# A change to a kernel

A Trainium2 kernel in raw Bass. Each change is traced through the code before it is run; then its result is given, and at the end why.

## The inputs

From the reference program:

~~~python
D_MODEL = 1024
BATCH = 1
SEQ = 256
DEPTH = 2
CTX_LEN = 256
GRID_W = 64
N_BRANCH = 3
BRANCH_W = D_MODEL // 2
RET_HEADS = 4
RET_DK = BRANCH_W // RET_HEADS
DIFF_HEADS = 4
DIFF_DV = BRANCH_W // DIFF_HEADS
DIFF_DQK = DIFF_DV // 2
MLP_GROUPS = 4
MLP_GW = BRANCH_W // MLP_GROUPS
CHUNK = 128
RET_CHUNK = 128
Q_BLOCK = 128
ROPE_BASE = 10000.0
EPS = 1e-6
KV_SIZES = (BRANCH_W, BRANCH_W, BRANCH_W, BRANCH_W)
REST_SIZES = (BRANCH_W,) * 7 + (N_BRANCH * D_MODEL,)
IN_SIZES = KV_SIZES + REST_SIZES
KV_COLS = 4 * BRANCH_W
IN_COLS = KV_COLS + 7 * BRANCH_W + N_BRANCH * D_MODEL
HEAD_DIM = 64
SB_HEADS = 8
FOX_HEADS = 8
DSA_HEADS = 8
DSA_KV_HEADS = 2
DSA_GROUP = DSA_HEADS // DSA_KV_HEADS
IDX_HEADS = 4
IDX_DIM = 64
BRANCH_WIDTH = SB_HEADS * HEAD_DIM
D_FF = 4 * D_MODEL
ROPE_THETA = 500000.0
ROT_DIM = HEAD_DIM // 4
TOPK_MAX = 256
NORM_EPS = 1e-6
COL_TOTAL = sum(COL_SIZES)
COL_SPLITS = tuple(sum(COL_SIZES[:i + 1]) for i in range(len(COL_SIZES) - 1))
def setup_inputs(seed=0):
    out = dict(first_inputs(seed))
    for name, value in second_inputs(seed + 1).items():
        if name != "x":
            out[name + "_2"] = value
    return out
def setup_inputs(seed=0):
    import zlib
    import numpy as np
    out = dict(_drawn_inputs(seed))
    spreads = {}
    factors = {'diff_lambda_k': 4.013, 'g_mix_2': 2.68, 'g_final_2': 2.712}
    for name, (base, spread) in spreads.items():
        noise = np.random.default_rng([zlib.crc32(name.encode()), seed]).standard_normal(out[name].shape)
        drawn = base * np.exp(spread * noise) if base else spread * noise
        out[name] = jnp.asarray(drawn.astype(out[name].dtype))
    for name, factor in factors.items():
        out[name] = (out[name] * factor).astype(out[name].dtype)
    return out
~~~

## The kernel

This version passes the check below. Parts that the changes do not touch are left out, as marked.

~~~python
import math
from contextlib import ExitStack, contextmanager
import numpy as np
import concourse.bass as bass
from concourse import mybir
F32, F32R, BF16, I32 = mybir.dt.float32, mybir.dt.float32r, mybir.dt.bfloat16, mybir.dt.int32
ACT, ALU, AX = mybir.ActivationFunctionType, mybir.AluOpType, mybir.AxisListType
P = 128
D = 1024
S = 256
TT = S // P
KT = D // P
CH = 512
SLAB_K = 2
MODZ, MODW, MODN = 8, 3, 256
SLOTS = 4
DEPTH = 2
W = 512
EPS = 1e-6
NEG = -1e30
# ... lines 21 to 30 left out
QA, KA, VA, QB, KB, VB, FL, QC, KC, VC, QI, KI, WI, GL = np.cumsum(
    [0, W, W, W, W, W, W, NF, W, 128, 128, 256, 64, NI]).tolist()
IN2 = GL + 3 * D
RK, RV, DKc, DV, RQ, RG, DQ, DG, MU, MV, MG = (i * W for i in range(11))
# ... lines 35 to 37 left out
    def __call__(self, sem, n=1):
# ... lines 39 to 53 left out
def constants():
    p = np.arange(P)
    tok = np.arange(S, dtype=np.float32)
    rows, cols = (np.arange(S) // 64).astype(np.float32), (np.arange(S) % 64).astype(np.float32)
# ... lines 58 to 68 left out
    pick = np.zeros((2, 2, 32, 4, 2, 2), np.float32)
# ... lines 70 to 74 left out
        ident=np.eye(P, dtype=np.float32), pick=pick.reshape(P, -1), rope_r=angles(DK1), rope_d=angles(DH), reach=reach,
# ... lines 76 to 86 left out
    half = np.stack([np.eye(P), np.where(p[None, :] > p[:, None], NEG, 0),
                     np.where(p[:, None] >= p[None, :], NEG, 0)], axis=1).astype(np.float32)
    return parts, dist.reshape(P, -1), head.reshape(P, -1), half.reshape(P, -1)
def packs(inp, parts, half):
# ... lines 91 to 98 left out
    return dict(cond=cond, small=np.concatenate(small, axis=1), stage=np.concatenate(stage, axis=1),
                const=np.concatenate(list(parts.values()), axis=1), pos=by_part(inp["positions_2"][0]))
def build(nc, g, out):
    sizes = {k: v.shape[1] for k, v in constants()[0].items()}
    place = {"at": (nc.sbuf_base + 31) // 32 * 32}
    def sb_at(name, shape, dt, offset):
        return nc.alloc_sbuf_tensor_at(name, shape, dt, offset=offset)
    def sb(name, shape, dt=F32):
        size = int(np.prod(shape[1:])) * mybir.dt.size(dt)
        at = place["at"]
# ... lines 109 to 111 left out
    with ExitStack() as ctx:
        def sem(name):
            return ctx.enter_context(nc.semaphore(name))
# ... lines 115 to 119 left out
        zb = place["at"]
        z = sb("z", [P, TT, 11 * W])
        z2 = sb_at("z2", [P, TT, GL], F32, zb)
        y2 = sb_at("y2", [P, TT, D], F32, zb + 24576)
        modz = sb_at("modz", [P, MODZ, SLAB_K, CH], F32, zb)
# ... lines 125 to 131 stand in the diff
        hparts = sb("hparts", [P, 2, KT, S], F32R)
        hhi, hlo = hparts[:, 0], hparts[:, 1]
        tb = place["at"]
# ... lines 135 to 153 left out
        normed = sb_at("normed", [P, TT, D], F32, place["o"] + D * 4)
# ... lines 155 to 175 left out
        modT = sb("modT", [P, 2, KT, 2])
        wsT = sb("wsT", [P, 4, P])
        const = sb("const", [P, sum(sizes.values())])
        starts = np.cumsum([0, *sizes.values()]).tolist()
        cst = {k: const[:, at:at + n] for (k, n), at in zip(sizes.items(), starts)}
        half = sb("half", [P, 3, P], BF16)
        ident, later, every, upto = cst["ident"], cst["later"], cst["every"], cst["upto"]
# ... lines 183 to 185 left out
        pick = cst["pick"].rearrange("p (c a) -> p c a", a=2)
        modw = sb("modw", [P, MODW, SLAB_K, CH])
        modrow = sb_at("modrow", [P, MODN], F32, eb)
# ... lines 189 to 195 left out
        bmodT = small[:, sm_at[0]:sm_at[1]].rearrange("p (l k) -> p l k", l=DEPTH)
        gpreT = small[:, sm_at[1]:sm_at[2]].rearrange("p (l k) -> p l k", l=DEPTH)
# ... lines 198 to 231 left out
        g_banks = ctx.enter_context(nc.psum_tensor("G", [P, 4, CH], F32))
        a_banks = ctx.enter_context(nc.psum_tensor("A", [P, 4, CH], F32))
        G = [g_banks[:, i] for i in range(4)]
# ... lines 235 to 240 stand in the diff
        STATE_BANKS = {0: [A[3], A[1]], 2: [A[2], A[3]]}
# ... lines 242 to 248 left out
        cond_in, consts_in, params_in, ctx_in, x_in = (sem(n) for n in ("cond_in", "consts_in", "params_in", "ctx_in", "x_in"))
        ident_in, stage_in = sem("ident_in"), sem("stage_in")
        tables_in, gains_in, final_in = sem("tables_in"), sem("gains_in"), sem("final_in")
        modz_full = [sem(f"modz_full{i}") for i in range(MODZ)]
        modw_full = [sem(f"modw_full{i}") for i in range(MODW)]
        mod_used, mod_copied = sem("mod_used"), sem("mod_copied")
# ... lines 255 to 258 left out
        hi_ready, lo_ready, weights_used = sem("hi_ready"), sem("lo_ready"), sem("weights_used")
        eps_set = sem("eps_set")
        act_step, dve_step = sem("act_step"), sem("dve_step")
        silu_c = sem("silu_c")
        lg_exp, lg_ready, lam_dot, lam_exp = sem("lg_exp"), sem("lg_ready"), sem("lam_dot"), sem("lam_exp")
        ang_ready, sin_ready = sem("ang_ready"), sem("sin_ready")
# ... lines 265 to 271 stand in the diff
            "rms_ready", "norm_ready", "h_turned", "h_high", "h_split"))
# ... lines 273 to 276 left out
        rope_in, rope_done = sem("rope_in"), sem("rope_done")
# ... lines 278 to 301 left out
        N_CONST, N_STAGE, N_TABLE = 1, 2, (2, 3)
        N_FIRST = sizes["ident"] + sizes["pick"]
# ... lines 304 to 309 left out
        FIRST = [(FL, CH), (FL + CH, NARROW), (FL + CH + NARROW, NARROW)]
# ... lines 311 to 317 stand in the diff
        Y_HOMES = [RG, DG]
# ... lines 319 to 323 left out
        def _(sp):
            w = Tally(sp)
            def slab(mat, row, col, slot, n=CH):
                sp.wait_ge(lo_ready, w(lo_ready))
                src = mat[bass.ds(row, SLAB_K * P), bass.ds(col, n)].rearrange("(k p) n -> p k n", p=P)
                sp.dma_start(raw[:, slot, :, 0:n], src).then_inc(raw_full[slot], 16)
# ... lines 330 to 332 left out
            flat = {k: g[k].rearrange("l r n -> (l r) n") for k in (
# ... lines 334 to 336 left out
            def mod_slab():
                i = mods["n"]
# ... lines 339 to 344 stand in the diff
                    if i >= MODZ:
                        sp.wait_ge(mod_used, w(mod_used))
                    sp.dma_start(modz[:, i % MODZ], src).then_inc(modz_full[i % MODZ], 16)
                else:
                    if i >= 4 * SLOTS + MODW:
# ... lines 350 to 357 stand in the diff
                        slab(wb, row_b + (u % 3) * W + s * SLAB_K * P, (u // 3) * CH, 2 * (u % 2) + s)
                for s0 in (0, 2):
                    for n in range(D // CH):
                        for s in range(2):
# ... lines 362 to 368 stand in the diff
                                mod_slab()
                    for c in range(3 * D // CH):
                        chunk(flat["w_in"], l * D, MG + W + c * CH)
# ... lines 372 to 403 left out
        def _(pool):
# ... lines 405 to 420 left out
        def _(act):
            w = Tally(act)
            def link(ins):
                ins.then_inc(act_step, 1)
                act.wait_ge(act_step, w(act_step))
            def split(slot, n=CH):
                act.wait_ge(raw_full[slot], w(raw_full[slot], 16))
                act.activation(whi[:, slot, :, 0:n], raw[:, slot, :, 0:n], ACT.Copy).then_inc(hi_ready, 1)
# ... lines 429 to 434 left out
            def evacuate(p, dst, func, scale=None, n=CH, beside=None):
                split_chunk_but_last(n, beside)
                for t in range(TT):
                    act.wait_ge(projected, w(projected))
                    act.activation(dst[t], G[2 * p + t][:, 0:dst[t].shape[-1]], func, scale=1.0 if scale is None else scale[t])\
                       .then_inc(evacuated, 1)
                split(SLOTS - 1, n)
                if beside is not None:
                    beside(SLOTS - 1)
# ... lines 444 to 460 left out
            def columns(dst, c):
                return [dst[:, t, bass.ds(c, CH)] for t in range(TT)]
            def norm(src):
# ... lines 464 to 466 left out
                act.activation(rms[:, 0:TT], ss[:, 0:TT], ACT.Sqrt, bias=eps[:], scale=1.0 / D).then_inc(rms_ready, 1)
            def turned_high(scale, shift, banks=HB, quarters=range(4), high=h_pairs[0]):
                for q in quarters:
                    act.wait_ge(h_turned, w(h_turned))
                    for k in range(2 * q, 2 * q + 2):
                        part = banks[q][:, (k % 2) * S:(k % 2 + 1) * S]
                        if shift is None:
                            ins = act.activation(high[q][:, k % 2], part, ACT.Copy, scale=scale(k))
                        else:
                            ins = act.activation(high[q][:, k % 2], part, ACT.Identity, scale=scale(k), bias=shift(k))
# ... lines 477 to 483 stand in the diff
                    act.wait_ge(turned, w(turned))
                    act.activation(dst, A[n % 4][:, 0:dst.shape[-1]], ACT.Copy, scale=scale).then_inc(turned_copied, 1)
            def split_high(dsts, bank=0):
                for n, dst in enumerate(dsts, bank):
                    act.wait_ge(split_turned, w(split_turned))
                    act.activation(dst, A[n % 4][:], ACT.Copy).then_inc(split_hi, 1)
            def two_kt(buf, n=KT):
                return [buf[:, 2 * q:2 * q + 2, :].rearrange("p k s -> p (k s)") for q in range(n // 2)]
            def square_sum(src, t, n):
                part = ss[:, 2 * n + t:2 * n + t + 1]
                act.activation(junk[:, n * CH:(n + 1) * CH], src, ACT.Square, accum_out=part).then_inc(squared, 1)
                act.wait_ge(squared, w(squared))
                if n == 0:
                    act.activation(dev[:, t:t + 1], part, ACT.Identity, scale=1.0 / D, bias=eps[:]).then_inc(dev_ready, 1)
                else:
                    act.wait_ge(dev_ready, w(dev_ready))
                    act.activation(rms[:, t:t + 1], part, ACT.Sqrt, scale=1.0 / D, bias=dev[:, t:t + 1]).then_inc(rms_ready, 1)
            def branch(u):
                act.wait_ge(weights_used, w(weights_used))
# ... lines 503 to 513 left out
            def merge(more, in_first, final=False, beside=None, first=0, edge=None):
# ... lines 515 to 545 left out
                for n in range(D // CH):
                    act.wait_ge(weights_used, w(weights_used))
                    split(2 * n)
                    for t in range(TT):
                        act.wait_ge(projected, w(projected))
                        act.activation(oproj[:, t, n * CH:(n + 1) * CH], G[2 * n + t][:], ACT.Copy).then_inc(out_evacuated, 1)
                    split(2 * n + 1)
            act.dma_start(cx[:], g["ctx"][0].rearrange("(t p) d -> p t d", p=P)).then_inc(ctx_in, 16)
            act.dma_start(const[:, 0:N_FIRST], g["p_const"][:, 0:N_FIRST]).then_inc(ident_in, 16)
# ... lines 555 to 557 left out
            act.activation(cond[:, 8:].rearrange("p (k n) -> p k n", k=KT)[:, :, 0:2], cT[:], ACT.Silu).then_inc(silu_c, 1)
            def tables(l):
                at = 0
                for part in dist_parts[l]:
# ... lines 562 to 605 stand in the diff
                            ins = act.activation(reachv[:, a, d], lg[:, l, d], ACT.Exp,
# ... lines 607 to 610 left out
                def copy_heads(g):
                    act.wait_ge(turned, w(turned))
                    dst, scale = heads_dst[g]
                    act.activation(dst.rearrange("p h s -> p (h s)"), A[g % 2][:], ACT.Copy, scale=scale).then_inc(turned_copied, 1)
                def beside_rv(s):
                    copy_heads(s)
                def beside_dv(s):
# ... lines 618 to 626 stand in the diff
                    stream_high(3, (s,)) if s < SLOTS - 1 else None
                def beside_dq(s):
# ... lines 629 to 643 stand in the diff
                if n in (1, 2):
# ... lines 645 to 647 left out
                def copy_states():
                    for b, bank in enumerate(STATE_BANKS[n]):
                        act.wait_ge(state_sum, w(state_sum))
                        act.activation(state[:, 2 * b:2 * b + 2].rearrange("p h d n -> p (h d n)"), bank[:], ACT.Copy,
# ... lines 652 to 658 stand in the diff
                    act.dma_start(posi[:], g["p_pos"]).then_inc(stage_in, 16)
                    decays((2, 3), l)
                    act.wait_ge(consts_in, w(consts_in, 16 * N_CONST))
# ... lines 662 to 688 left out
                for h in range(H1):
                    for i in range(TT):
                        act.wait_ge(diff_max, w(diff_max))
                        for b in range(2):
                            ins = act.activation(e[:, i, b, 0:nk], A[2 * i + b][:, 0:nk], ACT.Exp,
                                                 bias=nmx[:, i, b:b + 1], accum_out=sums[:, i, b:b + 1])
# ... lines 695 to 768 left out
            def layer(l):
# ... lines 770 to 915 left out
                for t in range(TT):
                    for n in range(D // CH):
                        if t == TT - 1:
                            act.wait_ge(weights_used, w(weights_used))
# ... lines 920 to 923 left out
                    act.activation(x[:, t, 0:CH], frelu[:, t], ACT.Copy, scale=rstd[:, t:t + 1]).then_inc(out_scaled, 1)
# ... lines 925 to 927 left out
        def _(dve):
            w = Tally(dve)
            def link(ins):
                ins.then_inc(dve_step, 1)
                dve.wait_ge(dve_step, w(dve_step))
            def norm(src):
                dve.wait_ge(rms_ready, w(rms_ready))
                link(dve.reciprocal(rstd[:, 0:TT], rms[:, 0:TT]))
                for t in range(TT):
# ... lines 937 to 943 stand in the diff
                    high, low = pairs[0][q], pairs[1][q]
                    dve.wait_ge(h_high, w(h_high))
                    parts = [(k, banks[q][:, (k % 2) * S:(k % 2 + 1) * S]) for k in range(2 * q, 2 * q + 2)]
                    if shift is not None:
                        for k, part in parts:
                            ins = dve.tensor_scalar(part, part, scale(k), shift(k), ALU.mult, ALU.add)
                        link(ins)
                        both = banks[q].rearrange("p (k s) -> p k s", k=2)
                        ins = dve.tensor_tensor(low, both, high.bitcast(F32), ALU.subtract)
                    else:
                        for k, part in parts:
                            ins = dve.scalar_tensor_tensor(low[:, k % 2], part, scale(k), high[:, k % 2].bitcast(F32),
                                                           ALU.mult, ALU.subtract)
                    ins.then_inc(h_split, 1)
# ... lines 958 to 963 left out
            def mod_slab():
                i = mods["n"]
                mods["n"] += 1
                c, q = divmod(i, SLOTS)
                slot = (4 * SLOTS + i) % MODW
                dve.wait_ge(modw_full[slot], w(modw_full[slot], 16))
                for kk in range(SLAB_K):
                    k = q * SLAB_K + kk
                    part = modw[:, slot, kk]
                    for a, bank, kept in mod_accs(c):
                        row = cond[:, 8 + 32 * k + a:9 + 32 * k + a]
                        if k == 0:
                            ins = dve.tensor_scalar(bank[:], part, row, None, ALU.mult)
                        else:
                            ins = dve.scalar_tensor_tensor(kept if k == KT - 1 else bank[:], part, row, bank[:], ALU.mult, ALU.add)
                    if kk < SLAB_K - 1:
                        link(ins)
                ins.then_inc(modw_used, 1)
                dve.wait_ge(modw_used, w(modw_used))
# ... lines 983 to 985 left out
            def sum_rows(c):
                dve.wait_ge(rows_turned, w(rows_turned))
                for a, bank, _ in mod_accs(c):
                    ins = dve.tensor_reduce(modsum[:, c, :, a], bank[:].rearrange("p (j k) -> p j k", k=P), AX.X, ALU.add)
                ins.then_inc(rows_summed, 1)
                dve.wait_ge(rows_summed, w(rows_summed))
# ... lines 992 to 999 stand in the diff
                link(dve.tensor_tensor(modT[:].rearrange("p c k a -> p (c k) a"), rows,
                                       bmodT[:, l, 0:2 * KT].unsqueeze(2).to_broadcast([P, 2 * KT, 2]), ALU.add))
                return dve.scalar_tensor_tensor(modT[:, 1], modT[:, 1], 1.0, gpreT[:, l].unsqueeze(2).to_broadcast([P, KT, 2]),
                                                ALU.add, ALU.mult)
            def first_tile(l, b):
                dve.wait_ge(tile_turned, w(tile_turned))
                for q in range(2 * b, 2 * b + 2):
# ... lines 1007 to 1012 left out
                    ins.then_inc(h_split, 1)
            def second_tile_low(l):
                for q in range(4):
# ... lines 1016 to 1019 left out
                    ins.then_inc(h_split, 1)
# ... lines 1021 to 1124 left out
            def angles():
# ... lines 1126 to 1134 left out
                src = ang[:, 1]
                for c in turn:
                    link(dve.scalar_tensor_tensor(ang[:, 2], ang[:, 3], -c, src, ALU.mult, ALU.add))
                    src = ang[:, 2]
                link(dve.tensor_scalar(ang[:, 2], ang[:, 2], math.pi, -math.pi, ALU.min, ALU.max))
                link(dve.scalar_tensor_tensor(ang[:, 3], ang[:, 2], -1.0, ang[:, 2], ALU.mult, ALU.max))
                dve.tensor_scalar(ang[:, 3], ang[:, 3], -1.0, math.pi / 2, ALU.mult, ALU.add).then_inc(ang_ready, 1)
# ... lines 1142 to 1145 left out
            dve.memset(modsum[:], 0.0).then_inc(dve_step, 1)
# ... lines 1147 to 1163 stand in the diff
                if n == 3:
                    decays((1,), l)
                def state_values():
                    dve.wait_ge(reach_ready, w(reach_ready))
                    for h in range(H1):
                        for t in range(TT):
                            dst = e[:, h % 2, t, h // 2 * 2 * DK1:]
# ... lines 1171 to 1175 left out
                def state_values_from_bank():
                    homes = z[:, :, RQ:RQ + 4 * W].rearrange("p b (a n) -> p b a n", a=2)
                    dve.wait_ge(reach_ready, w(reach_ready))
                    for t in range(TT):
                        values = G[2 + t][:].rearrange("p (b a n) -> p b a n", b=2, a=2)
                        for d in range(2):
                            at = (t * 2 + d) * DK1
# ... lines 1183 to 1547 left out
        def _(pe):
            w = Tally(pe)
            def product(bank, hi, lo, slot, kk, n, first, last):
                pe.matmul(bank, hi, whi[:, slot, kk, 0:n], start=first, stop=False)
                pe.matmul(bank, hi, wlo[:, slot, kk, 0:n], start=False, stop=False)
                return pe.matmul(bank, lo, whi[:, slot, kk, 0:n], start=False, stop=last)
            def slab(banks, hi, lo, s, n=CH, tiles=TT, ready=projected, fresh=False, slot=None, free=None):
                pe.wait_ge(lo_ready, w(lo_ready))
                if fresh:
                    pe.wait_ge(h_split, w(h_split))
                for t in range(tiles):
                    if free is not None:
                        pe.wait_ge(free, w(free))
                    for kk in range(SLAB_K):
                        k = s * SLAB_K + kk
                        cols = slice(t * P, (t + 1) * P)
                        ins = product(banks[t][:, 0:n], hi[s][:, kk, cols], lo[s][:, kk, cols], s if slot is None else slot, kk, n,
                                      k == 0, k == KT - 1)
                    if s == SLOTS - 1:
                        ins.then_inc(ready, 1)
                if s < SLOTS - 1:
                    ins.then_inc(weights_used, 1)
# ... lines 1570 to 1599 left out
            def turn_tokens(src, banks, quarters):
                for q in quarters:
                    for b in range(2):
                        k = 2 * q + b
                        for t in range(TT):
                            ins = pe.transpose(banks[q][:, b * S + t * P:b * S + (t + 1) * P], src[:, t, k * P:(k + 1) * P], ident)
                    ins.then_inc(h_turned, 1)
# ... lines 1607 to 1620 left out
                def part(t, s):
                    for kk in range(SLAB_K):
                        k = s * SLAB_K + kk
                        cols = slice(t * P, (t + 1) * P)
                        ins = product(G[t][:], hhi[:, k, cols], hlo[:, k, cols], s, kk, CH, k == 0, k == KT - 1)
                    return ins
# ... lines 1627 to 1662 left out
            def close_by_token(banks, hi, lo, k0, ready, split_waits=False, turn=None):
                for t in range(TT):
                    for n in range(D // CH):
                        for s in range(2):
                            if t == 0:
                                pe.wait_ge(lo_ready, w(lo_ready))
# ... lines 1669 to 1675 left out
                            if s == 1:
                                ins.then_inc(ready, 1)
                            elif t == TT - 1:
                                ins.then_inc(weights_used, 1)
# ... lines 1680 to 1686 left out
            mods = {"n": 0}
# ... lines 1688 to 1707 stand in the diff
                    for j in range(CH // P):
                        ins = pe.transpose(A[2 + a][:, j * P:(j + 1) * P], modacc[:, a, j * P:(j + 1) * P], ident)
# ... lines 1710 to 1713 left out
            def branch(u):
                b = u % 3
                for s in range(2):
                    slot = 2 * (u % 2) + s
                    pe.wait_ge(lo_ready, w(lo_ready))
# ... lines 1719 to 1728 left out
                    if s == 0:
                        ins.then_inc(weights_used, 1)
            def merge(ready, y, gate=None, late_bank=False, first=0, edge=None, turn=None):
# ... lines 1732 to 1760 left out
                pe.wait_ge(norm_ready, w(norm_ready, TT))
                edge()
                for n in range(D // CH):
                    for s in range(2):
                        slab(G[2 * n:2 * n + 2], *h_pairs, 2 + s, ready=ready, slot=2 * n + s)
# ... lines 1766 to 1783 stand in the diff
                else:
                    pe.wait_ge(h_split, w(h_split))
                    turn_tokens(normed, HB_EDGE, (3,))
# ... lines 1787 to 1805 stand in the diff
                        for t in range(TT):
                            values = e[:, h % 2, t, h // 2 * 2 * DK1:(h // 2 + 1) * 2 * DK1] if full else z[:, h // 2, (RQ, DQ)[h % 2]:(RQ, DQ)[h % 2] + W].rearrange(
# ... lines 1808 to 1817 left out
                def head_group(g):
                    if g >= 2:
                        pe.wait_ge(turned_copied, w(turned_copied))
                    c = (RK, RQ, DKc, DQ)[g // 2]
                    turn_group(A[g % 2], [(c, g % 2 * 2), (c, g % 2 * 2 + 1)])
# ... lines 1823 to 1829 stand in the diff
                        for g in ((4,), (5,), (6, 7), ())[s]:
                            head_group(g)
                if n == 2:
# ... lines 1833 to 1835 left out
                    pe.wait_ge(evacuated, w(evacuated, TT))
# ... lines 1837 to 1850 stand in the diff
                        if s < SLOTS - 1:
                            turn_tokens(normed, HB_EDGE, (s,))
                    pe.wait_ge(turned_copied, w(turned_copied, 2))
                    continue
                elif is_x:
                    for c in range(4):
                        banks = G[2 * (c % 2):2 * (c % 2) + 2]
# ... lines 1858 to 1860 left out
                        for s in range(SLOTS):
# ... lines 1862 to 1864 left out
                                turn_rows(SLOTS)
# ... lines 1866 to 1872 stand in the diff
                            beside_values(c, s)
# ... lines 1874 to 1918 left out
                for h in range(H1):
# ... lines 1920 to 1942 left out
                    for t in range(TT):
# ... lines 1944 to 1948 left out
                        for b in range(nb):
                            val = cdv[:, b] if b < TT else z[:, b % TT, DV:DV + W]
                            ins = pe.matmul(G[t][:, 0:P], aT[:, t, b * P:(b + 1) * P], val[:, h * P:(h + 1) * P],
# ... lines 1952 to 1957 stand in the diff
                                        start=True, stop=True)
# ... lines 1959 to 1974 left out
            def layer(l):
                pe.sem_inc(evacuated, 2 * TT)
                pe.wait_ge(evacuated, w(evacuated, TT))
# ... lines 1978 to 2194 left out
def kernel(**inputs):
    import concourse.bacc as bacc
    from concourse.bass_utils import run_bass_kernel_spmd
    nc = bacc.Bacc("TRN2", target_bir_lowering=False, num_devices=1, dynamic_dma_scratch_size=1024)
# ... lines 2199 to 2204 stand in the diff
    out = nc.dram_tensor("result", (1, S, D), F32, kind="ExternalOutput").ap()
    build(nc, g, out)
    return run_bass_kernel_spmd(nc, [arrays], core_ids=[0]).results[0]["result"]
~~~

## The check

Each version is built for the chip and then run in the instruction-level simulator with its race detector on. The run must end, and the outputs must be finite and agree with the reference within bounds. A version can fail by a data race, a semaphore race, a deadlock, NaN or inf, wrong values, a read of memory that it has not written, or a refusal by the build. The simulator fills memory that was never written with NaN and refuses most reads of bytes that still belong to an earlier tile.

## Change 1, to the kernel above

~~~diff
--- before.py
+++ after.py
@@ -125,7 +125,6 @@
         dist_parts = [[sb_at("dist0", [P, 3, TT * S], F32, zb + 32768)],
                       [sb_at(f"dist1_{n}", [P, 2 - n, TT * S], F32, zb + at) for n, at in enumerate((16384, 38912))]]
         dists = [[part[:, a] for part in parts for a in range(part.shape[1])] for parts in dist_parts]
-        wsins = [sb_at(f"wsin{n}", [P, 4, P], F32, zb + at) for n, at in enumerate((40960, 20480))]
         gate_row = sb_at("gate_row", [P, D], F32, zb + 32768)
         frelu = sb_at("frelu", [P, TT, CH], F32, zb)
         gfin = sb_at("gfin", [P, D], F32, zb + 24576)
@@ -235,6 +234,7 @@
         A = [a_banks[:, i] for i in range(4)]
         HB = [A[2], A[3], G[2], G[3]]
         HB_EDGE = [A[2], A[3], A[2], A[3]]
+        HB_FIRST = [A[0], A[1], A[3], A[2]]
         HB_OUT = [A[0], A[1], A[2], A[3]]
         PAIR = [a_banks[:, 0:2], g_banks[:, 2:4]]
         OUT = [A[2], A[3]]
@@ -265,7 +265,6 @@
         projected, evacuated, out_projected, out_evacuated = (sem(n) for n in (
             "projected", "evacuated", "out_projected", "out_evacuated"))
         mod_turned, modT_ready = sem("mod_turned"), sem("modT_ready")
-        ws_turned, wsT_ready = sem("ws_turned"), sem("wsT_ready")
         decay_exp, decay_built, reach_ready = (sem(n) for n in (
             "decay_exp", "decay_built", "reach_ready"))
         rms_ready, norm_ready, h_turned, h_high, h_split = (sem(n) for n in (
@@ -311,7 +310,10 @@
         SECOND = [QA, KA, QB, KB, VA]
         BESIDE = {(2, 1): (0,), (2, 2): (1,), (3, 0): (2,), (3, 1): (3,), (3, 2): (4,), (3, 3): (5,),
                   (4, 0): (8, 9), (4, 1): (10, 11, 12), (4, 2): (6, 7)}
-        MOD_BESIDE = {0: (3, 6, 9, 12, 13, 15, 17, 22, 23, 25, 26, 30, 31, 32, 33, 35), 1: (3, 4, 5, 14, 17, 18, 22, 23),
+        MOD_ORDER = (0, 2, 1, 3)
+        HALVES = [[(c, s) for c in range(3) for s in part] for part in ((0, 1), (2, 3))]
+        MOD_FIRST = {(1, 1): 3, (2, 0): 1, (2, 1): 4, (0, 3): 1, (1, 3): 1, (2, 3): 1}
+        MOD_BESIDE = {0: (12, 13, 15, 17, 22, 23, 25, 26, 30, 31, 32, 33, 35), 1: (3, 4, 5, 14, 17, 18, 22, 23),
                       3: (3, 4, 5, 18, 19, 22, 23, 24)}
         LATE = [MV, RG, DG, MU, MG]
         GATE_HOMES = [RK, RQ, DKc, DQ, RV, DV]
@@ -339,6 +341,8 @@
                 mods["n"] += 1
                 l, r = divmod(i, 6 * SLOTS)
                 c, q = divmod(r, SLOTS)
+                if i < 4 * SLOTS:
+                    c = MOD_ORDER[c]
                 src = flat["w_mod"][l * D + q * SLAB_K * P:l * D + (q + 1) * SLAB_K * P, c * CH:(c + 1) * CH]
                 src = src.rearrange("(k p) n -> p k n", p=P)
                 if i < 4 * SLOTS:
@@ -350,8 +354,13 @@
                         sp.wait_ge(modw_used, w(modw_used))
                     sp.dma_start(modw[:, i % MODW], src).then_inc(modw_full[i % MODW], 16)
             sp.dma_start(cT[:].rearrange("p k a -> p (k a)"), g["p_cond"]).then_inc(cond_in, 16)
-            for _ in range(4 * SLOTS):
+            for _ in range(2 * SLOTS):
                 mod_slab()
+            def first_chunks():
+                for n, (c, s) in enumerate(HALVES[0] + HALVES[1]):
+                    slab(flat["w_in"], s * SLAB_K * P, (RK, RQ, DKc)[c], n % SLOTS)
+                    for _ in range(MOD_FIRST.get((c, s), 0)):
+                        mod_slab()
             def merge(wb, wo, row_b, row_o):
                 for u in range(6):
                     for s in range(2):
@@ -362,7 +371,11 @@
                             slab(wo, row_o + (s0 + s) * SLAB_K * P, n * CH, 2 * n + s)
             for n, (is_x, l, full) in enumerate(PASSES):
                 if full:
+                    if n == 0:
+                        first_chunks()
                     for c, col in enumerate([RK, RQ, DKc, DQ, RV, DV] + LATE):
+                        if n == 0 and c < 3:
+                            continue
                         for s in range(SLOTS):
                             slab(flat["w_in"], l * D + s * SLAB_K * P, col, s)
                             for _ in range(MOD_BESIDE[n].count(c * SLOTS + s)):
@@ -477,7 +490,7 @@
                     ins.then_inc(h_high, 1)
             def stream_high(n, quarters):
                 a = 0 if PASSES[n][0] else 1
-                turned_high(lambda k: modT[:, 1, k, a:a + 1], lambda k: modT[:, 0, k, a:a + 1], HB if n == 0 else HB_EDGE,
+                turned_high(lambda k: modT[:, 1, k, a:a + 1], lambda k: modT[:, 0, k, a:a + 1], HB_FIRST if n == 0 else HB_EDGE,
                             quarters, (h_ctx_pairs if n == 2 else h_pairs)[0])
             def copy_turned(dsts, scales):
                 for n, (dst, scale) in enumerate(zip(dsts, scales)):
@@ -562,44 +575,63 @@
                     n = part.shape[1] * TT * S
                     act.dma_start(part[:].rearrange("p a n -> p (a n)"), g["k_dist"][:, at:at + n]).then_inc(tables_in, 16)
                     at += n
-                act.dma_start(wsins[l][:], g["mlp_w_s"][l].rearrange("a i j -> i a j")).then_inc(tables_in, 16)
-            def mod_copy(bank, dst, chunks=2):
-                act.wait_ge(mod_used, w(mod_used, chunks * SLOTS))
-                act.activation(dst[:], bank[:, 0:MODN], ACT.Copy).then_inc(mod_copied, 1)
+                act.dma_start(wsT[:], g["mlp_w_s"][l].rearrange("a j i -> j a i")).then_inc(tables_in, 16)
+            def mod_copy():
+                act.wait_ge(mod_used, w(mod_used, 2 * SLOTS))
+                act.activation(modrow[:], A[2][:, 0:MODN], ACT.Copy).then_inc(mod_copied, 1)
+            def first_chunks():
+                mod_copy()
+                split(0)
+                act.wait_ge(modT_ready, w(modT_ready))
+                for q in range(2):
+                    stream_high(0, (q,))
+                    split(1 + q)
+                split(3)
+                for slot in range(2):
+                    act.wait_ge(weights_used, w(weights_used))
+                    split(slot)
+                for slot in range(2, 4):
+                    act.wait_ge(weights_used, w(weights_used))
+                    split(slot)
+                    if slot == 2:
+                        mod_copy()
+                act.dma_start(const[:, N_FIRST:], g["p_const"][:, N_FIRST:]).then_inc(consts_in, 16)
+                tables(0)
+                act.wait_ge(modT_ready, w(modT_ready))
+                for q in range(2):
+                    stream_high(0, (2 + q,))
+                    act.wait_ge(weights_used, w(weights_used))
+                    split(q)
+                for c, col in enumerate((RK, RQ, DKc)):
+                    act.wait_ge(weights_used, w(weights_used))
+                    split((2 * c + 2) % SLOTS)
+                    for t in range(TT):
+                        act.wait_ge(projected, w(projected))
+                        act.activation(z[:, t, col:col + W], (G[0:2], G[2:4], A[0:2])[c][t][:], ACT.Copy).then_inc(evacuated, 1)
+                    split((2 * c + 3) % SLOTS)
             for n, (is_x, l, full) in enumerate(PASSES):
                 if n == 0:
                     act.wait_ge(ctx_in, w(ctx_in, 16))
                     norm(cx)
                     act.wait_ge(lg_ready, w(lg_ready))
                     act.activation(lgt[:, 2], lgt[:, 1], ACT.Exp, scale=-1.0).then_inc(lg_exp, 1)
-                    mod_copy(G[0], modrow, 4)
-                    split(0)
-                    act.wait_ge(modT_ready, w(modT_ready))
-                    for s in range(1, SLOTS):
-                        stream_high(n, (s - 1,))
-                        split(s)
-                stream_high(n, ((3,), (2, 3), (2, 3), (3,))[n])
-                if n == 0:
-                    def later_tables(s):
-                        if s == 1:
-                            act.dma_start(const[:, N_FIRST:], g["p_const"][:, N_FIRST:]).then_inc(consts_in, 16)
-                            tables(0)
+                    first_chunks()
+                else:
+                    stream_high(n, (None, (2, 3), (2, 3), (3,))[n])
                 if n in (1, 2):
                     norm(oproj)
                 def decays(heads, l):
                     for h in heads:
                         if h >= 2:
                             act.wait_ge(decay_built, w(decay_built))
-                        if h == 1 and l == 0:
-                            act.wait_ge(wsT_ready, w(wsT_ready))
                         act.activation(A[1 - h % 2][:] if l == 0 else e[:, h % 2, 0], dists[l][0], ACT.Exp, scale=lg[:, l, 0, h:h + 1])
                         act.activation(e[:, h % 2, 1], dists[l][1], ACT.Exp, scale=lg[:, l, 1, h:h + 1]).then_inc(decay_exp, 1)
                 if is_x:
                     pass_by(0)
                     if n == 3:
                         decays((2, 3), l)
-                else:
-                    evacuate(0, columns(z, RK), ACT.Copy, beside=later_tables if n == 0 else None)
+                elif n == 2:
+                    evacuate(0, columns(z, RK), ACT.Copy)
                 def reach(l):
                     for a in range(4):
                         for d in range(2):
@@ -618,9 +650,7 @@
                     for g in ((4,), (5,), (6, 7), ())[s]:
                         copy_heads(g)
                 def beside_ctx_dv(s):
-                    if s == 0:
-                        copy_ws()
-                    elif s < SLOTS - 1:
+                    if 0 < s < SLOTS - 1:
                         act.wait_ge(turned, w(turned))
                         act.activation(cdkT[:, 2 * s - 2:2 * s].rearrange("p h s -> p (h s)"), A[2 - s][:], ACT.Copy)\
                            .then_inc(turned_copied, 1)
@@ -629,15 +659,12 @@
                     if s == SLOTS - 2:
                         act.wait_ge(decay_built, w(decay_built, 2))
                 ctx_values = [cdv[:, t] for t in range(TT)]
-                def copy_ws():
-                    act.wait_ge(ws_turned, w(ws_turned))
-                    act.activation(wsT[:].rearrange("p a i -> p (a i)"), A[0][:], ACT.Copy).then_inc(wsT_ready, 1)
                 if is_x:
                     pass_by(1)
-                else:
-                    evacuate(1, columns(z, RQ if full else RV), ACT.Copy)
+                elif n == 2:
+                    evacuate(1, columns(z, RV), ACT.Copy)
                 if n == 0:
-                    copy_ws()
+                    act.wait_ge(evacuated, 3 * TT)
                     act.wait_ge(lg_ready, w(lg_ready))
                     act.wait_ge(tables_in, w(tables_in, 16 * N_TABLE[l]))
                     decays((0, 1), l)
@@ -652,7 +679,7 @@
                                        scale=DK1 ** -0.5).then_inc(state_copied, 1)
                 if is_x:
                     pass_by(0)
-                else:
+                elif n == 2:
                     evacuate(0, columns(z, DKc), ACT.Copy)
                 if n == 0:
                     act.dma_start(stage[:], g["p_stage"]).then_inc(stage_in, 16)
@@ -937,7 +964,7 @@
                     dve.tensor_scalar(normed[:, t], src[:, t], rstd[:, t:t + 1], None, ALU.mult).then_inc(norm_ready, 1)
             def stream_low(n, quarters):
                 a = 0 if PASSES[n][0] else 1
-                turned_low(lambda k: modT[:, 1, k, a:a + 1], lambda k: modT[:, 0, k, a:a + 1], HB if n == 0 else HB_EDGE,
+                turned_low(lambda k: modT[:, 1, k, a:a + 1], lambda k: modT[:, 0, k, a:a + 1], HB_FIRST if n == 0 else HB_EDGE,
                            quarters, h_ctx_pairs if n == 2 else h_pairs)
             def turned_low(scale, shift, banks=HB, quarters=range(4), pairs=h_pairs):
                 for q in quarters:
@@ -992,8 +1019,15 @@
             def gate_rows(c, l):
                 link(dve.tensor_tensor(modG[:, l], mod_rows(c, 2), bmodT[:, l, 2 * KT:].unsqueeze(2).to_broadcast([P, KT, 2]), ALU.add))
                 return dve.tensor_tensor(modG[:, l], modG[:, l], gpostT[:, l].unsqueeze(2).to_broadcast([P, KT, 2]), ALU.mult)
-            def mod_ps(bank, n, at=0):
-                return bank[:, 2 * at:2 * (at + n)].rearrange("p (k a) -> p k a", a=2)
+            def first_shift_scale(half):
+                ks = slice(half * KT // 2, (half + 1) * KT // 2)
+                rows = A[2][:, MODN:MODN + 4 * KT].rearrange("p (c k a) -> p c k a", c=2, a=2)[:, :, ks]
+                bias = bmodT[:, 0, 0:2 * KT].rearrange("p (c k) -> p c k", c=2)[:, :, ks].unsqueeze(3).to_broadcast([P, 2, KT // 2, 2])
+                dve.wait_ge(mod_turned, w(mod_turned))
+                link(dve.tensor_tensor(modT[:, :, ks], rows, bias, ALU.add))
+                dve.scalar_tensor_tensor(modT[:, 1, ks], modT[:, 1, ks], 1.0, gpreT[:, 0, ks].unsqueeze(2).to_broadcast([P, KT // 2, 2]),
+                                         ALU.add, ALU.mult).then_inc(modT_ready, 1)
+                dve.wait_ge(modT_ready, w(modT_ready))
             def mod_rows(c, count):
                 return modsum[:, c:c + count].rearrange("p c j a -> p (c j) a")
             def shift_scale(rows, l):
@@ -1147,17 +1181,19 @@
             dve.wait_ge(dve_step, w(dve_step))
             for n, (is_x, l, full) in enumerate(PASSES):
                 if n == 0:
-                    dve.wait_ge(mod_turned, w(mod_turned))
-                    shift_scale(mod_ps(A[0], 2 * KT), l).then_inc(modT_ready, 1)
-                    dve.wait_ge(modT_ready, w(modT_ready))
+                    for half_k in range(2):
+                        first_shift_scale(half_k)
+                        stream_low(0, (2 * half_k, 2 * half_k + 1))
                 def decays(heads, l):
                     for h in heads:
                         dve.wait_ge(decay_exp, w(decay_exp))
                         both = A[1 - h % 2][:] if l == 0 else e[:, h % 2, 0]
                         link(dve.tensor_tensor(both, both, e[:, h % 2, 1], ALU.mult))
                         dve.tensor_tensor(decay[:, h], both, dists[l][2], ALU.mult).then_inc(decay_built, 1)
-                stream_low(n, (range(4), (2, 3), (2, 3), (3,))[n])
+                if n > 0:
+                    stream_low(n, (None, (2, 3), (2, 3), (3,))[n])
                 if n == 0:
+                    dve.wait_ge(h_split, SLOTS)
                     mod_slabs(4)
                 if n == 1:
                     residual(cx)
@@ -1688,20 +1724,59 @@
             def mod_slab(bank):
                 i = mods["n"]
                 mods["n"] += 1
-                c, q = divmod(i, SLOTS)
+                c, q = MOD_ORDER[i // SLOTS], i % SLOTS
                 pe.wait_ge(modz_full[i % MODZ], w(modz_full[i % MODZ], 16))
                 for h in range(2):
                     for kk in range(SLAB_K):
                         at = 32 * (2 * h + kk)
                         ins = pe.matmul(bank[at:at + 32, 0:MODN], cond[:, 8 + 32 * (q * SLAB_K + kk) - 2 * c:][:, 0:32],
-                                        modz[:, i % MODZ, kk, h * MODN:(h + 1) * MODN], start=i == 0,
-                                        stop=i == 4 * SLOTS - 1, skip_group_check=True)
+                                        modz[:, i % MODZ, kk, h * MODN:(h + 1) * MODN], start=i % (2 * SLOTS) == 0,
+                                        stop=i % (2 * SLOTS) == 2 * SLOTS - 1, skip_group_check=True)
                 ins.then_inc(mod_used, 1)
             def mod_turn(bank, src):
-                turned_rows = bank[:, 0:32].rearrange("p (c j a) -> p j c a", j=2, a=2)
+                turned_rows = bank[:, MODN:MODN + 4 * KT].rearrange("p (c j a) -> p j c a", j=2, a=2)
                 for j in range(2):
-                    ins = pe.matmul(turned_rows[:, j], src[:, j * P:(j + 1) * P], pick[:], start=True, stop=True)
+                    ins = pe.matmul(turned_rows[:, j], src[:, j * P:(j + 1) * P], pick[:], start=True, stop=True, skip_group_check=True)
                 ins.then_inc(mod_turned, 1)
+            def first_chunks():
+                def part(n, c, s, fresh=False):
+                    pe.wait_ge(lo_ready, w(lo_ready))
+                    if fresh:
+                        pe.wait_ge(h_split, w(h_split))
+                    banks = (G[0:2], G[2:4], A[0:2])[c]
+                    for t in range(TT):
+                        for kk in range(SLAB_K):
+                            k = s * SLAB_K + kk
+                            cols = slice(t * P, (t + 1) * P)
+                            ins = product(banks[t][:], hhi[:, k, cols], hlo[:, k, cols], n % SLOTS, kk, CH, k == 0, k == KT - 1)
+                        if s == SLOTS - 1:
+                            ins.then_inc(projected, 1)
+                    if s < SLOTS - 1:
+                        ins.then_inc(weights_used, 1)
+                pe.wait_ge(silu_c, w(silu_c))
+                for i in range(2 * SLOTS):
+                    if i == 5:
+                        pe.wait_ge(ident_in, w(ident_in, 16))
+                        pe.wait_ge(norm_ready, w(norm_ready, TT))
+                        turn_tokens(normed, HB_FIRST, (0, 1))
+                    mod_slab(A[2])
+                pe.wait_ge(mod_copied, w(mod_copied))
+                mod_turn(A[2], modrow)
+                for r in range(28):
+                    pe.transpose(A[3][:, r % 4 * P:(r % 4 + 1) * P], normed[:, 0, r % 8 * P:(r % 8 + 1) * P], ident)
+                for n, (c, s) in enumerate(HALVES[0]):
+                    part(n, c, s, c == 0)
+                    for _ in range((0, 0, 5, 3, 0, 0)[n]):
+                        mod_slab(A[2])
+                    if n == 3:
+                        turn_tokens(normed, HB_FIRST, (2,))
+                        pe.wait_ge(mod_copied, w(mod_copied))
+                        mod_turn(A[2], modrow)
+                    if n == 4:
+                        pe.wait_ge(modT_ready, w(modT_ready, 2))
+                        turn_tokens(normed, HB_FIRST, (3,))
+                for n, (c, s) in enumerate(HALVES[1]):
+                    part(n + len(HALVES[0]), c, s, c == 0)
             def turn_rows(used, rows=2):
                 pe.wait_ge(modw_used, w(modw_used, used))
                 for a in range(rows):
@@ -1766,18 +1841,7 @@
             pe.wait_ge(lo_ready, w(lo_ready, SLOTS))
             for n, (is_x, l, full) in enumerate(PASSES):
                 if n == 0:
-                    pe.wait_ge(silu_c, w(silu_c))
-                    for c in range(4):
-                        if c == 3:
-                            pe.wait_ge(ident_in, w(ident_in, 16))
-                            pe.wait_ge(norm_ready, w(norm_ready, TT))
-                            turn_tokens(normed, HB, range(4))
-                        for s in range(SLOTS):
-                            mod_slab(G[0])
-                    pe.wait_ge(mod_copied, w(mod_copied))
-                    mod_turn(A[0], modrow)
-                    for r in range(32):
-                        pe.transpose(A[1][:, r % 4 * P:(r % 4 + 1) * P], normed[:, 0, r % 8 * P:(r % 8 + 1) * P], ident)
+                    first_chunks()
                 elif n < 3:
                     pe.wait_ge(h_split, w(h_split, 2))
                     turn_tokens(normed, HB_EDGE, (2, 3))
@@ -1787,19 +1851,14 @@
                 if n < 3:
                     pe.sem_inc(evacuated, 2 * TT)
                 h = h_ctx_pairs if n == 2 else h_pairs
-                for c in range(2):
+                if n == 0:
+                    w(evacuated, 3 * TT)
+                for c in range(2 if n > 0 else 0):
                     if n in (1, 2):
                         pe.wait_ge(out_evacuated, w(out_evacuated, TT))
                     pe.wait_ge(evacuated, w(evacuated, TT))
                     for s in range(SLOTS):
-                        slab(G[2 * c:2 * c + 2], *h, s, fresh=c == 0 and (n == 0 or s >= 2), ready=rope_in if is_x else projected)
-                def turn_ws():
-                    pe.wait_ge(tables_in, w(tables_in, 16 * N_TABLE[l]))
-                    for b in range(4):
-                        ins = pe.transpose(A[0][:, b * P:(b + 1) * P], wsins[l][:, b], ident)
-                    ins.then_inc(ws_turned, 1)
-                if n == 0:
-                    turn_ws()
+                        slab(G[2 * c:2 * c + 2], *h, s, fresh=c == 0 and s >= 2, ready=rope_in if is_x else projected)
                 def sum_states():
                     for h in range(H1):
                         pe.wait_ge(state_v, w(state_v))
@@ -1823,7 +1882,6 @@
                 def beside_values(c, s):
                     if c == 2:
                         if s == 0 and n == 0:
-                            pe.wait_ge(wsT_ready, w(wsT_ready))
                             pe.wait_ge(decay_built, w(decay_built, H1))
                         head_group(s)
                     if c == 3:
@@ -1837,14 +1895,11 @@
                     for s in range(SLOTS):
                         slab(G[2:4], *h, s)
                         if s == 0:
-                            turn_ws()
                             pe.wait_ge(norm_ready, w(norm_ready, TT))
                             pe.wait_ge(state_copied, w(state_copied))
                         elif s < SLOTS - 1:
                             if s == 1:
                                 pe.wait_ge(state_copied, w(state_copied))
-                            else:
-                                pe.wait_ge(wsT_ready, w(wsT_ready))
                             turn_group(A[2 - s], [(DKc, 2 * s - 2), (DKc, 2 * s - 1)])
                             if s == 2:
                                 pe.wait_ge(h_split, w(h_split))
@@ -1866,7 +1921,7 @@
                             if n == 3 and (c, s) == (3, 2):
                                 turn_rows(2 * SLOTS)
                 else:
-                    for c in range(4):
+                    for c in range(1, 4):
                         pe.wait_ge(evacuated, w(evacuated, TT))
                         for s in range(SLOTS):
                             slab(G[2 * (c % 2):2 * (c % 2) + 2], *h_pairs, s)
@@ -1952,6 +2007,8 @@
                                             start=b == 0, stop=b == nb - 1)
                         ins.then_inc(diff_out, 1)
                 pe.wait_ge(mlp_vn, w(mlp_vn))
+                if n in (0, 3):
+                    pe.wait_ge(tables_in, w(tables_in, 16 * N_TABLE[l]))
                 for t in range(TT):
                     for b in range(4):
                         ins = pe.matmul(A[t][:, b * P:(b + 1) * P], wsT[:, b], z[:, t, MV + b * P:MV + (b + 1) * P],
@@ -2199,6 +2256,7 @@
     parts, dist, head, half = constants()
     inputs = {n: np.asarray(inputs[n]) for n in _INS}
     arrays = {n: inputs[n] for n in _LARGE} | {"k_dist": dist, "k_head": head}
+    arrays["mlp_w_s"] = inputs["mlp_w_s"].transpose(0, 1, 3, 2)
     arrays |= {"p_" + n: a for n, a in packs(inputs, parts, half).items()}
     arrays = {"in_" + n: np.ascontiguousarray(a) for n, a in arrays.items()}
     g = {n[3:]: nc.dram_tensor(n, a.shape, mybir.dt.from_np(a.dtype), kind="ExternalInput").ap() for n, a in arrays.items()}
~~~

### Trace

1. Hunks in order.
- `wsins` is removed. `HB_FIRST = [A0,A1,A3,A2]` is added. `ws_turned`/`wsT_ready` are removed. New tables are `MOD_ORDER`, `HALVES`, `MOD_FIRST` and a shorter `MOD_BESIDE[0]`.
- SP: 8 mod slabs first, then 12 weight slabs in half order with 11 mod slabs among them.
- ACT: `tables` loads `wsT` directly; `mod_copy` reads A[2] twice; `first_chunks` is new; `act.wait_ge(evacuated, 3 * TT)` is added; `copy_ws` goes.
- DVE: `first_shift_scale(half)`, `stream_low` in halves, `dve.wait_ge(h_split, SLOTS)`.
- PE: `mod_slab` uses groups of 8, `mod_turn` writes A[2][256:288], `first_chunks` and `w(evacuated, 3 * TT)` are new; `turn_ws` goes; a `tables_in` wait stands before the MLP product at n 0 and 3.
- Host: `mlp_w_s` is transposed.

2. Does `wsT` hold the same values? Before, partition i of `wsins` was transposed to partition j. The host now swaps i and j, and `"a j i -> j a i"` puts j on partitions. Same values. The first read follows `pe.wait_ge(tables_in, w(tables_in, 16 * N_TABLE[l]))`: 32 for l=0 (dist0 and wsT), 80 for l=1 (two dists and wsT). Both totals are full counts.

3. dist1 lies at zb+16384..20480, which is MU and MV of token tile 0, and at 38912..40960, MU of tile 1; z2 lies over the first of these too. The call to `tables(1)` is left out. The same call loads dist1 over bytes that the MLP branch needs, so its place must follow those reads.

4. SP mod count: 3+1+4+1+1+1 = 11, so i reaches 18; i=16..18 go to `modw`, and the removed positions 3, 6, 9 are those three. Slabs i=8..15 wait `mod_used` 1..8, all met by the first eight PE slabs. Weight slab 4 (slot 0) needs the low part of slab 0, whose split follows the first `mod_copy`. Slab 5 needs slab 1, split after `stream_high(0, (0,))`. PE wants mod slab 12 after part 2, and SP reaches it after slab 5. No cycle.

5. Mod arithmetic. Group 0 has c = 0 and 2, group 1 has c = 1 and 3. Start at i=0 and i=8 touches each quadrant once, and clears bits only. The turned columns are (chunk, h, j, a), so chunk 0 gives shift k 0..3 and chunk 2 scale k 0..3; `ks` for half 0 is 0:4. Half 1 takes k 4..7 from chunks 1 and 3. Correct.

6. Bank A[2] conflicts? PE's i=8 follows parts 0..2, and part 0 waited for `h_split` 1, which DVE gives after `first_shift_scale(0)`; ACT's copy is behind `mod_copied` 1. The second copy waits `mod_used` 16, and PE then waits `mod_copied` 2 before turning. Quarter 3 into A[2] waits `w(modT_ready, 2)`. The middle A[3] transposes are PE only. DVE's `mod_slabs` on A[2], A[3] follow `h_split` 4, hence after ACT's high reads. `modrow` is rewritten by ACT only after `modT_ready` 1, so the first turn has read it.

7. Banks A[0:2] for chunk DKc: parts 4 and 5 write them after `h_split` 2, so ACT and DVE are through with quarters 0 and 1. Ordered.

8. Slots and `weights_used`. ACT splits 0,1,2,3 freely, then slots 0..3 after parts 0..3, slots 0,1 after parts 4,5, slot 2 after part 6, slot 3 after `projected` of part 7. For c=1, parts 8 and 9 release slots 0 and 1; for c=2, parts 10 and 11 release slots 2 and 3. These last four hold DQ, which PE takes next. Matches.

9. modz against z: RK tile 0 covers zb..2048, modz slot 0. RK is evacuated after part 7, and PE's last mod slab follows part 3. Ordered. dist0 begins at 32768, where modz ends.

10. DVE operands: bias is [P,2,4,2] with a zero step, three free dimensions, and only one input is in PSUM. The `scalar_tensor_tensor` runs after `link`. It closes as far as printed; the Trainium skill names 3-D patterns for the two-tensor form.

11. `evacuated` on PE: `pe.sem_inc(evacuated, 2 * TT)` gives 4 after `first_chunks`. The tally skips 6, so the first wait (DQ into G[2:4]) is 8 = 4 + RK 2 + RQ 2. The next is 10, DKc. PE's own 4 come earlier in its stream, so these thresholds are fixed.

12. `evacuated` on ACT: `act.wait_ge(evacuated, 3 * TT)` is 6. Which increments can meet it? ACT's six evacuations can, with no help. PE's 4 with ACT's first 2 (RK) can too. What orders PE's 4 against this wait? PE issues them after dispatching part 11. ACT waits for `projected` from part 11's matmul, not for the `sem_inc`. Nothing returns from ACT to PE in between. So the 4 may arrive before or after, and 6 does not prove that DKc has left A[0:2].

13. What does the wait guard? The next line that touches a bank is `act.activation(A[1 - h % 2][:] ...)`, h=0 writing A[1], which the DKc tile 1 evacuation reads. Both are on ACT, whose queue is strict FIFO, so values probably survive. The wait itself is still ambiguous. In the earlier kernel PE added 4 before the chunk 0 product, so every ACT evacuation came after it through `projected`; here RK and RQ evacuations run unordered with it.

14. Removed waits: in pass 2 `turn_group` to A[0] at s=2 loses the `wsT_ready` wait, but A[0] had no other printed writer there once `turn_ws` is gone. The `decays` h=1 wait guarded `copy_ws`, also gone.

15. Weighing: the order of slabs, banks, values and z aliasing closes. The one defect is step 12, present on every schedule as a wait at 6 that two sets of increments can meet. The forecast is a semaphore race reported on `evacuated`; if the detector accepts such a wait, the version should pass with right values.

Verdict before the run: it fails with a semaphore race (chance of passing: 42 in 100).

### Result

The version failed with a semaphore race.

~~~text
SemaphoreRace: Activation (I-1512) waits for semaphore $147 evacuated >= 6, which can be met by Activation (I-1496) (incremented it to 3), Activation (I-1498) (incremented it to 4), PE (I-6962) (incremented it to 8) and also by Activation (I-1496) (incremented it to 3), Activation (I-1498) (incremented it to 4), Activation (I-1505) (incremented it to 9), Activation (I-1507) (incremented it to 10): on hardware the wait may pass after either.
~~~

## Trying a fix

Step 12 found this fault. I-1512 is `act.wait_ge(evacuated, 3 * TT)`; the PE instruction I-6962 is the `sem_inc` of 4, and I-1505 and I-1507 fit the two DKc evacuations. A repair must count all ten increments, so that no smaller set meets the wait.

~~~diff
--- before.py
+++ after.py
@@ -665,5 +665,5 @@
                     evacuate(1, columns(z, RV), ACT.Copy)
                 if n == 0:
-                    act.wait_ge(evacuated, 3 * TT)
+                    act.wait_ge(evacuated, 5 * TT)
                     act.wait_ge(lg_ready, w(lg_ready))
                     act.wait_ge(tables_in, w(tables_in, 16 * N_TABLE[l]))
~~~

The threshold becomes 10: four from PE and six from ACT, exactly what precedes the wait, so DKc must have left A[0:2]. Later ACT increments follow the wait. PE reaches its `sem_inc` without needing anything that ACT does after the wait, so no deadlock is in sight. PE's printed waits at 8 and 10 already include its four. The remaining risk is a left-out wait for RK at 6, or another fault that the stop hid later in the pass. Chance of passing: 77 in 100.

The patched version passed the check.

The run confirms that a wait at 10 passes the whole check and that no further fault shows; the patched version was not run on a chip. The patch cures the fault: the wait now proves that both DKc evacuations are complete. It gives up no part of the change, but ACT now always waits for PE's 4 too. Moving the `sem_inc` ahead of `first_chunks()` would still need the 10. A repair in general need not count ten, as the try has it: on a semaphore that only these six evacuations increment, a wait at 6 would do.

## Why change 1 failed

The rule, which the message bears out: for a wait for at least a count, an increment that it does not count and that can stand in for a counted one must be ordered after the wait or after the increments that it counts. PE's 4 and DKc's two are not ordered with each other, and either can complete the 6 before the other arrives.

Before the change, `decays` for h=1 waited on `wsT_ready`, which in the printed lines only ACT's `copy_ws` increments.

Chip: unclear. The early pass is real, but the Trainium skill's PSUM page calls ACT's queue strict FIFO, and the DKc read and the later write of `A[1]` are both on ACT. Whether the early pass does harm there was not run.

The trace in hindsight. Step 12 decided it, and the pass of the patched version, which changes only that threshold, bears it out.

Step 13 is false in "RK and RQ evacuations run unordered with it". Of those two only RQ does. Part 11 waits `lo_ready` for slot 3, whose split ACT issues after both RK evacuations, so RK's two come before PE's 4. This agrees with the message: both of its alternatives start at the increment to 3, so RK's two are common to both.

The result settles step 15's doubt whether the detector accepts such a wait. Step 3 rested on the left-out `tables(1)` call, and step 14 on printed writers only. The runs showed no second fault.

To carry over. When a change adds a wait or moves an increment, list every increment of the semaphore that can arrive before the wait passes. Check that each one that the wait does not count and that can stand in for a counted one is ordered after the wait or after the increments that it counts. Then check that the counted ones include the work that the wait is meant to guard.
